# A change to a kernel

A Trainium2 kernel in Tile. Each change is traced through the code before it is run; then its result is given, and at the end why.

## The inputs

From the reference program:

~~~python
D_MODEL = 1024
BATCH = 1
SEQ = 512
DEPTH = 2
N_MIXERS = 2
N_A = (DEPTH + 1) // 2
N_B = DEPTH // 2
MLA_HEADS = 16
MLA_Q_RANK = 512
MLA_KV_RANK = 256
MLA_NOPE = 64
MLA_ROPE = 32
MLA_V = 64
MLA_IN = MLA_Q_RANK + MLA_KV_RANK + MLA_ROPE
DSA_HEADS = 16
DSA_KV_HEADS = 4
DSA_GROUP = DSA_HEADS // DSA_KV_HEADS
DSA_HEAD_DIM = 64
IDX_HEADS = 8
IDX_DIM = 64
TOPK_MAX = 256
DSA_IN = (DSA_HEADS * DSA_HEAD_DIM + 2 * DSA_KV_HEADS * DSA_HEAD_DIM
          + IDX_HEADS * IDX_DIM + IDX_DIM + IDX_HEADS)
MEM_LEN = 256
XA_HEADS = 4
XA_HEAD_DIM = D_MODEL // XA_HEADS
FFN_HIDDEN = -(-8 * D_MODEL // (3 * 256)) * 256
REL_BUCKETS = 32
REL_MAX_DIST = 128
Q_BLOCK = 128
ROPE_BASE = 10000.0
LN_EPS = 1e-5
RMS_EPS = 1e-6
ALPHA = (2 * DEPTH) ** 0.25
BETA = (8 * DEPTH) ** -0.25
kernel_name = "hybrid_mla_dsa_deepnorm_block"
gather_rows = jax.vmap(lambda table, idx: table[idx])
_drawn_inputs = setup_inputs
def setup_inputs(seed: int = 0) -> dict:
    key = jax.random.key(seed)
    ks = jax.random.split(key, 24)
    f32 = jnp.float32
    def w(k, shape, fan_in, scale=1.0):
        return jax.random.normal(k, shape, f32) * (fan_in ** -0.5) * scale
    x = jax.random.normal(ks[0], (BATCH, SEQ, D_MODEL), f32)
    mem = jax.random.normal(ks[1], (BATCH, MEM_LEN, D_MODEL), f32)
    offset = jax.random.randint(ks[2], (BATCH, 1), 0, 1024, dtype=jnp.int32)
    positions = (offset + jnp.arange(SEQ, dtype=jnp.int32)[None, :]).astype(jnp.int32)
    rel_bias = jax.random.normal(ks[3], (REL_BUCKETS, DSA_HEADS), f32) * 0.5
    return {
        "x": x,
        "mem": mem,
        "positions": positions,
        "rel_bias": rel_bias,
        "mla_w_in": w(ks[4], (N_A, D_MODEL, MLA_IN), D_MODEL),
        "mla_q_norm": 1.0 + 0.01 * jax.random.normal(ks[5], (N_A, MLA_Q_RANK), f32),
        "mla_w_uq": w(ks[6], (N_A, MLA_Q_RANK, MLA_HEADS * (MLA_NOPE + MLA_ROPE)), MLA_Q_RANK),
        "mla_kv_norm": 1.0 + 0.01 * jax.random.normal(ks[7], (N_A, MLA_KV_RANK), f32),
        "mla_w_ukv": w(ks[8], (N_A, MLA_KV_RANK, MLA_HEADS * (MLA_NOPE + MLA_V)), MLA_KV_RANK),
        "mla_w_o": w(ks[9], (N_A, MLA_HEADS * MLA_V, D_MODEL), MLA_HEADS * MLA_V, BETA),
        "dsa_w_in": w(ks[10], (N_B, D_MODEL, DSA_IN), D_MODEL),
        "dsa_w_o": w(ks[11], (N_B, DSA_HEADS * DSA_HEAD_DIM, D_MODEL), DSA_HEADS * DSA_HEAD_DIM, BETA),
        "xa_w_q": w(ks[12], (DEPTH, D_MODEL, D_MODEL), D_MODEL),
        "xa_w_kv": w(ks[13], (DEPTH, D_MODEL, 2 * D_MODEL), D_MODEL),
        "xa_w_o": w(ks[14], (DEPTH, D_MODEL, D_MODEL), D_MODEL, BETA),
        "ffn_w_in": w(ks[15], (DEPTH, D_MODEL, 2 * FFN_HIDDEN), D_MODEL),
        "ffn_w_down": w(ks[16], (DEPTH, FFN_HIDDEN, D_MODEL), FFN_HIDDEN, BETA),
        "ln_g": 1.0 + 0.01 * jax.random.normal(ks[17], (DEPTH, 3, D_MODEL), f32),
        "ln_b": 0.01 * jax.random.normal(ks[18], (DEPTH, 3, D_MODEL), f32),
    }
def setup_inputs(seed=0):
    import zlib
    import numpy as np
    out = dict(_drawn_inputs(seed))
    spreads = {}
    factors = {'mla_q_norm': 8.0, 'mla_kv_norm': 8.0}
    for name, (base, spread) in spreads.items():
        noise = np.random.default_rng([zlib.crc32(name.encode()), seed]).standard_normal(out[name].shape)
        drawn = base * np.exp(spread * noise) if base else spread * noise
        out[name] = __import__('jax').numpy.asarray(drawn.astype(out[name].dtype))
    for name, factor in factors.items():
        out[name] = (out[name] * factor).astype(out[name].dtype)
    return out
~~~

## The kernel

This version passes the check below. Parts that the changes do not touch are left out, as marked.

~~~python
import math
from contextlib import ExitStack
import numpy as np
import concourse.bass as bass
import concourse.tile as tile
from concourse import mybir
from concourse.masks import make_identity
from concourse._compat import with_exitstack
F32 = mybir.dt.float32
FR = mybir.dt.float32r
I32 = mybir.dt.int32
AF = mybir.ActivationFunctionType
ALU = mybir.AluOpType
AX = mybir.AxisListType
PSUM = bass.MemoryType.PSUM
DRAM = bass.MemoryType.DRAM
P = 128
S = 512
D = 1024
NT = S // P
NK = D // P
MEM = 256
FFN = 2816
NJ = FFN // P
FFN_GROUPS = ((0, 4), (4, 8), (8, 12), (12, 16), (16, 22))
NG = len(FFN_GROUPS) - 1
FS = FFN_GROUPS[NG][0] * P
ALPHA = 4.0 ** 0.25
LN_EPS = 1e-5
RMS_EPS = 1e-6
BIG = 2.0 ** 100
TOPK = 128
GW = 640
WARM = 8
INV_FREQ = [1.0, 0.5623413324356079, 0.3162277638912201, 0.17782793939113617,
# ... lines 36 to 38 left out
BUCKET_LO = [0, 1, 2, 3, 4, 5, 6, 7, 8, 9, 10, 11, 12, 13, 14, 15, 16, 19, 21, 24, 27, 31, 35, 40,
# ... lines 40 to 48 left out
    lo = np.array(BUCKET_LO, np.float32)
    hi = np.concatenate([lo[1:], [np.float32(3e38)]])
    lo[0] = -3e38
# ... lines 52 to 54 left out
    oh = ((d[None] >= lo[:, None]) & (d[None] < hi[:, None])).astype(np.float32)
    return c, oh
@with_exitstack
def tile_hybrid_mla_dsa_deepnorm_block(ctx: ExitStack, tc: tile.TileContext, A: dict, out: bass.AP):
    nc = tc.nc
    cp = ctx.enter_context(tc.tile_pool(name="cp", bufs=1))
    wp = ctx.enter_context(tc.tile_pool(name="wp", bufs=5))
    tp = ctx.enter_context(tc.tile_pool(name="tp", bufs=2))
    pp = ctx.enter_context(tc.tile_pool(name="pp", bufs=4, space=PSUM))
    dp = ctx.enter_context(tc.tile_pool(name="dp", bufs=1, space=DRAM))
    uid = [0]
    def nm(s):
        uid[0] += 1
        return f"{s}_{uid[0]}"
    def t2(dt=F32, shape=(P, 512)):
        return tp.tile(list(shape), dt, tag="t2", name=nm("t2"), bufs=37)
    def t8(dt=FR, shape=(P, 4, 512)):
        return tp.tile(list(shape), dt, tag="t8", name=nm("t8"), bufs=9)
    def small(n=1):
        return tp.tile([P, n], F32, tag="sm", name=nm("sm"), bufs=32)
    def bank(tag, shape=(P, 512)):
        return pp.tile(list(shape), F32, tag=tag, name=nm("ps"))
    def split(h, l, src, eng=None):
        nc.scalar.copy(h, src)
        (eng or nc.vector).tensor_tensor(l, src, h.bitcast(F32), op=ALU.subtract)
    def split_pe(h, l, ps):
        nc.scalar.copy(h, ps)
        nc.tensor.matmul(ps, identn, h, start=False, stop=True, skip_group_check=True)
        nc.scalar.copy(l, ps)
    def chunk(src, shape, eng=None):
        n = int(np.prod(shape[1:]))
        raw = wp.tile([P, 1024], F32, tag="raw", name=nm("raw"), bufs=4)
        nc.sync.dma_start(raw[:, :n], src)
        h = wp.tile([P, 1024], FR, tag="wh", name=nm("wh"))
        l = wp.tile([P, 1024], FR, tag="wl", name=nm("wl"))
        split(h[:, :n], l[:, :n], raw[:, :n], eng)
        if len(shape) == 2:
            return h[:, :n], l[:, :n]
        k = shape[1]
        return (h[:, :n].rearrange("p (k m) -> p k m", k=k), l[:, :n].rearrange("p (k m) -> p k m", k=k))
    def mm3(ps, st, mv, start, stop, more=False):
        nc.tensor.matmul(ps, st[0], mv[0], start=start, stop=False, skip_group_check=more)
        nc.tensor.matmul(ps, st[0], mv[1], start=False, stop=False, skip_group_check=more)
        nc.tensor.matmul(ps, st[1], mv[0], start=False, stop=stop, skip_group_check=more)
    ident = cp.tile([P, P], F32, name="ident")
    make_identity(nc, ident)
    warm = pp.tile([P, 512], F32, tag="b", name="warm")
    for _ in range(WARM):
        nc.tensor.matmul(warm[:, 0:P], ident, ident, start=True, stop=True)
    identr = cp.tile([P, P], FR, name="identr")
    nc.vector.tensor_copy(identr, ident)
    identn = cp.tile([P, P], FR, name="identn")
# ... lines 107 to 111 left out
    cst = cp.tile([P, 8], F32, name="cst")
    mhalf = cp.tile([P, 1], F32, name="mhalf")
    nc.gpsimd.memset(mhalf, -0.5)
    X = [None, None]
    def x_of(tt):
        return X[tt // 2][:, tt % 2]
    def load_x(src):
        for i in range(2):
            X[i] = t8(F32, (P, 2, D))
            nc.sync.dma_start(X[i], src[2 * P * i:2 * P * i + 2 * P, :].rearrange("(t p) d -> p t d", p=P))
    xsp = dp.tile([S, D], F32, name="xsp")
    scr = dp.tile([5, 16, P, GW], F32, name="scr")
    vscr = dp.tile([16, GW], F32, name="vscr")
    flag = cp.tile([1, 1], I32, name="flag")
    ones = cp.tile([P, 1], F32, name="ones")
    nc.gpsimd.memset(ones, 1.0)
    def hi_lo(src, rows, cols):
        res = []
        for op, arg in ((ALU.arith_shift_right, 16), (ALU.bitwise_and, 0xFFFF)):
            i_ = t2(I32)
            f_ = t2()
            nc.vector.tensor_scalar(i_[:rows, :cols], src, arg, None, op0=op)
            nc.vector.tensor_copy(f_[:rows, :cols], i_[:rows, :cols])
            res.append(f_)
        return res
    raw_x = [t8(F32) for _ in range(2)]
    raw_w = [wp.tile([P, 4, 256], F32, tag="raw", name=nm("raw"), bufs=4) for _ in range(2)]
    xr = A["xT"].rearrange("c p (k t) -> c p k t", k=2)
    wr = A["w_ckv"].rearrange("c p (k m) -> c p k m", k=4)
    for i in range(2):
        nc.sync.dma_start(raw_x[0][:, i], xr[0, :, i])
        nc.scalar.dma_start(raw_w[0][:, 2 * i:2 * i + 2], wr[0, :, 2 * i:2 * i + 2])
    nc.sync.dma_start(raw_x[0][:, 2:4], xr[1])
    nc.scalar.dma_start(raw_w[1], wr[1])
    nc.sync.dma_start(raw_x[1][:, 0:2], xr[2])
    nc.sync.dma_start(raw_x[1][:, 2:4], xr[3])
    NR, NC = 73, 7
    def general_bias():
        yield
        pn = t2(I32)
        for i in range(2):
# ... lines 153 to 170 left out
        with tc.If(r != 0):
            pk_, pq_ = t2(I32), tp.tile([P, NT], I32, tag="sm", name=nm("sm"), bufs=32)
# ... lines 173 to 216 left out
        for oh, (lo, hi) in zip(ohs, cols):
            nc.sync.dma_start(oh[0:32, 0:hi - lo], A["onehot"][:, lo:hi])
        yield
        for oh, (lo, hi) in zip(ohs, cols):
# ... lines 221 to 226 left out
    def bias_rows(h):
        dst = scr[0, h]
        nc.sync.dma_start(bass.AP(tensor=dst.tensor, offset=dst.offset, ap=[[GW + 1, P], [1, GW - 1]]),
                          vscr[h:h + 1, 0:GW - 1].broadcast_to((P, GW - 1)))
    def rstd_of(var, scale, eps):
        a = small()
        nc.gpsimd.tensor_scalar(a, var, scale, eps, op0=ALU.mult, op1=ALU.add)
        b = small()
        nc.gpsimd.tensor_tensor(b, a, mhalf, op=ALU.pow)
        return b
    def k_of(tiles, k):
        h, l = tiles[k // 4]
        return h[:, k % 4], l[:, k % 4]
    def load_ln(i, j):
        gb = t8(F32, (P, 2, D))
        nc.sync.dma_start(gb[:, 0], A["ln_g"][i, j:j + 1].broadcast_to((P, D)))
        nc.sync.dma_start(gb[:, 1], A["ln_b"][i, j:j + 1].broadcast_to((P, D)))
        return gb
    LASTS = (((0, 512), (512, 1024)), ((0, 704), (704, 1024)))
    TAIL = ((0, 256), (256, 512))
    class Norm:
        def __init__(self, gb, last=False, spill=False):
            self.gb, self.last, self.spill = gb, last, spill
            self.stats = {}
            self.XT = None if last else [(t8(), t8()) for _ in range(2)]
        def stat(self, tt, n, c0=0, c1=512):
            if tt not in self.stats:
                self.stats[tt] = small(24)
                self.ns = {**getattr(self, "ns", {}), tt: 0}
            i = self.ns[tt]
            self.ns[tt] += 1
            nc.vector.bn_stats(self.stats[tt][:, 6 * i:6 * i + 6], x_of(tt)[:, 512 * n + c0:512 * n + c1])
        def finish(self, tt):
# ... lines 260 to 288 left out
            if self.spill:
                nc.sync.dma_start(xsp[P * tt:P * tt + P, :], x_of(tt))
    def residual(ps, tt, n, first, c0=0, c1=512):
        x = x_of(tt)[:, 512 * n + c0:512 * n + c1]
        ps = ps[:, c0:c1]
        if first:
            nc.vector.scalar_tensor_tensor(x, x, ALPHA, ps, op0=ALU.mult, op1=ALU.add)
        else:
            nc.vector.tensor_tensor(x, x, ps, op=ALU.add)
    def out_proj(src, w, kc, norm, first):
        nk = 2 * kc
        for n in range(2):
            ws = [chunk(w(n, c), (P, 2, 512)) for c in range(kc)] if n else None
            if n == 0:
                ps = [bank("b") for _ in range(NT)]
                for c in range(kc):
                    wh, wl = chunk(w(n, c), (P, 2, 512))
                    for i in range(2):
                        k = 2 * c + i
                        sh, sl = src(k)
                        for tt in range(NT):
                            ts_ = slice(P * tt, P * tt + P)
                            mm3(ps[tt], (sh[:, ts_], sl[:, ts_]), (wh[:, i], wl[:, i]), k == 0, k == nk - 1)
                for tt in range(NT):
                    residual(ps[tt], tt, n, first)
                    if norm:
                        norm.stat(tt, n)
            else:
                for tt in range(NT):
                    ts_ = slice(P * tt, P * tt + P)
                    parts = TAIL if norm.last and tt == NT - 1 else ((0, 512),)
                    for c0, c1 in parts:
                        p1 = bank("b")
                        for k in range(nk):
                            sh, sl = src(k)
                            wh, wl = ws[k // 2]
                            mm3(p1[:, c0:c1], (sh[:, ts_], sl[:, ts_]), (wh[:, k % 2, c0:c1], wl[:, k % 2, c0:c1]), k == 0, k == nk - 1)
                        if tt and c0 == 0:
                            norm.finish(tt - 1)
                        residual(p1, tt, n, first, c0, c1)
                        norm.stat(tt, n, c0, c1)
                norm.finish(NT - 1)
    HALVES = ((0, 256), (256, 512))
    def proj(ps, w, XT, cols):
        for k in range(NK):
            xh, xl = k_of(XT, k)
            mm3(ps[:, cols[0]:cols[1]], (w[0][:, k], w[1][:, k]),
                (xh[:, cols[0]:cols[1]], xl[:, cols[0]:cols[1]]), k == 0, k == NK - 1)
    def proj_tiles(ws, XT, halves):
        pss = [bank("a") for _ in ws]
        if halves:
            for cols in HALVES:
                for ps, w in zip(pss, ws):
                    proj(ps, w, XT, cols)
        else:
            for ps, w in zip(pss, ws):
                proj(ps, w, XT, (0, 512))
        return pss
    class Softmax:
        def __init__(self, parts):
            self.parts = parts
            self.nb, self.sm = small(4), small(4)
        def exp(self, i, src, scale, in1=None):
            Sx, nb = self.parts[i], self.nb[:, i:i + 1]
            if in1 is not None:
                nc.vector.tensor_tensor_reduce(out=Sx, in0=src, in1=in1, op0=ALU.add, op1=ALU.min,
                                               scale=-scale, scalar=3e38, accum_out=nb)
                src, scale = Sx, -1.0
            else:
                nc.vector.tensor_reduce(nb, src, axis=AX.X, op=ALU.max)
                nc.vector.tensor_scalar(nb, nb, -scale, None, op0=ALU.mult)
            nc.scalar.activation(Sx, src, AF.Exp, bias=nb, scale=scale, accum_out=self.sm[:, i:i + 1])
        def bcast(self, dst):
            rc = small(4)
            nc.vector.reciprocal(rc, self.sm)
            nc.gpsimd.tensor_copy(dst, rc.unsqueeze(2).broadcast_to((P, 4, 64)))
            return self.parts
        def normalise(self):
            rc = small(4)
            nc.vector.reciprocal(rc, self.sm)
            for i, Sx in enumerate(self.parts):
                nc.vector.tensor_scalar(Sx, Sx, rc[:, i:i + 1], None, op0=ALU.mult)
            return self.parts
    def ts_of(tt):
        return slice(P * tt, P * tt + P)
    XT = [(t8(), t8()) for _ in range(2)]
# ... lines 375 to 377 left out
    def trig():
# ... lines 379 to 384 left out
        for _ in range(2):
# ... lines 386 to 390 left out
        MAGIC = 1.5 * 2.0 ** 23
# ... lines 392 to 410 left out
    TK, T0, T1 = t2(), t2(), t2()
# ... lines 412 to 414 left out
    for c in range(4):
        h, l = XT[c // 2]
        rx, rw = raw_x[c // 2], raw_w[c // 2]
        if c % 2 == 0:
            wh = wp.tile([P, 4, 256], FR, tag="wh", name=nm("wh"))
            wl = wp.tile([P, 4, 256], FR, tag="wl", name=nm("wl"))
        step = 1 if c == 0 else 2
# ... lines 422 to 443 left out
    steps = trig()
    def rms_t(ps, n, tt, g, dst):
        jk = t2()
        ss = small()
        nc.scalar.activation(jk[:, :n], ps[:, :n], AF.Square, accum_out=ss)
        rs = rstd_of(ss, 1.0 / n, RMS_EPS)
        cn = t2()
        nc.vector.scalar_tensor_tensor(cn[:, :n], ps[:, :n], rs, g, op0=ALU.mult, op1=ALU.mult)
        pt = bank("b", (P, 4, P))
        for k in range(n // P):
            nc.tensor.transpose(pt[:, k], cn[:, P * k:P * k + P], ident)
        ts_ = slice(P * tt, P * tt + P)
        split(dst[0][:, :, ts_], dst[1][:, :, ts_], pt[:, 0:n // P])
    MSC = 96.0 ** -0.5
    wts = {}
    V = {}
    OF = {}
# ... lines 461 to 469 left out
        ts_ = slice(P * kt, P * kt + P)
# ... lines 471 to 476 left out
        ps = bank("a")
# ... lines 478 to 506 left out
        pr, e = h // 2, h % 2
# ... lines 508 to 524 left out
        nc.vector.tensor_tensor(tq, pq, (T0, T1)[e], op=ALU.mult)
# ... lines 526 to 528 left out
    def mla_scores(h, q):
# ... lines 530 to 533 left out
        for qt in range(NT):
            n = P * (qt + 1)
            N = max(n, 256)
# ... lines 537 to 541 left out
    def mla_t(h, sx):
        pr, e = h // 2, h % 2
        if e == 0:
            OF[pr] = t2(), t2(F32, (P, 4, 2, 64))
        of, rb = OF[pr]
        Ss = sx.bcast(rb[:, :, e])
        PT = []
# ... lines 549 to 562 left out
        pr, e = h // 2, h % 2
        of, rb = OF[pr]
# ... lines 565 to 591 left out
    for h in range(16):
        PT = mla_t(h, Ss.pop(h))
# ... lines 594 to 600 left out
        if h == 0:
            next(table)
        else:
            bias_rows(h - 1)
    bias_rows(15)
    load_x(A["x"])
    def load_mem():
        m = []
        for c in range(2):
            raw = wp.tile([P, 4, 256], F32, tag="raw", name=nm("raw"), bufs=4)
            nc.sync.dma_start(raw, A["memT"][c])
            for i in range(2):
                h, l = t2(FR, (P, 2, 256)), t2(FR, (P, 2, 256))
                split(h, l, raw[:, 2 * i:2 * i + 2])
                m += [(h[:, 0], l[:, 0]), (h[:, 1], l[:, 1])]
        return m
    def xa_kv(i, hd, m):
        pk = bank("a", (P, 2, 256))
        for dt in range(2):
            wh, wl = chunk(A["xa_k"][i, 2 * hd + dt], (P, NK, P))
            for k in range(NK):
                mm3(pk[:, dt], (wh[:, k], wl[:, k]), m[k], k == 0, k == NK - 1)
        Kt = (t2(FR, (P, 2, 256)), t2(FR, (P, 2, 256)))
        split(Kt[0], Kt[1], pk)
        ws = [chunk(A["xa_v"][i, hd, c], (P, 4, 256)) for c in range(2)]
        pv = bank("a", (P, 2, 256))
        for mt in range(2):
            for k in range(NK):
                ms = slice(P * mt, P * mt + P)
                w = ws[k // 4]
                mm3(pv[:, mt], (m[k][0][:, ms], m[k][1][:, ms]), (w[0][:, k % 4], w[1][:, k % 4]), k == 0, k == NK - 1)
        Vt = (t2(FR, (P, 2, 256)), t2(FR, (P, 2, 256)))
        split(Vt[0], Vt[1], pv)
        return Kt, Vt
    def cross(i, XT, m, kv0):
        OT = []
        kvs = {0: kv0}
        def q_proj(hd):
            ws = [chunk(A["xa_q"][i, 2 * hd + dt], (P, NK, P)) for dt in range(2)]
            pq = proj_tiles(ws, XT, hd == 0)
            Q = []
            for dt in range(2):
                q = (t2(FR), t2(FR))
                split(q[0], q[1], pq[dt])
                Q.append(q)
            return Q
        def scores(hd, Q):
            Kt = kvs[hd][0]
            Sp = [t2(), t2()]
            sx = Softmax([Sp[qt // 2][:, 256 * (qt % 2):256 * (qt % 2) + 256] for qt in range(NT)])
            for qt in range(NT):
                ps = bank("b")
                ts_ = slice(P * qt, P * qt + P)
                for dt in range(2):
                    mm3(ps[:, 0:256], (Q[dt][0][:, ts_], Q[dt][1][:, ts_]), (Kt[0][:, dt], Kt[1][:, dt]), dt == 0, dt == 1)
                sx.exp(qt, ps[:, 0:256], 1.0 / 16.0)
            return sx
        def pv(hd, sx):
            Ss = sx.normalise()
            Vt = kvs[hd][1]
            PT = []
            for mb in range(2):
                pt = bank("a")
                for qt in range(NT):
                    nc.tensor.transpose(pt[:, P * qt:P * qt + P], Ss[qt][:, P * mb:P * mb + P], ident)
                p_ = (t2(FR), t2(FR))
                split(p_[0], p_[1], pt)
                PT.append(p_)
            for dt in range(2):
                po = bank("a")
                ds_ = slice(P * dt, P * dt + P)
                for mb in range(2):
                    mm3(po, (Vt[0][:, mb, ds_], Vt[1][:, mb, ds_]), PT[mb], mb == 0, mb == 1)
                o = (t2(FR), t2(FR))
                split(o[0], o[1], po)
                OT.append(o)
        Q = q_proj(0)
        for hd in range(4):
            Ss = scores(hd, Q)
            if hd < 3:
                Q = q_proj(hd + 1)
                kvs[hd + 1] = xa_kv(i, hd + 1, m)
            pv(hd, Ss)
        return OT
    def sp_operands(e, o):
        lo, hi = slice(0, 256), slice(256, 512)
        s12, s34 = t2(), t2()
        g = nc.gpsimd
        a11, oh, ol = t2(FR), t2(FR), t2(FR)
        split(a11[:, lo], a11[:, hi], e[:, lo])
        split(oh, ol, o)
        g.tensor_tensor(s12[:, lo], e[:, hi], o[:, hi], op=ALU.add)
        g.tensor_tensor(s12[:, hi], s12[:, lo], e[:, lo], op=ALU.subtract)
        g.tensor_tensor(s34[:, lo], e[:, lo], e[:, hi], op=ALU.subtract)
        g.tensor_tensor(s34[:, hi], o[:, lo], s12[:, hi], op=ALU.subtract)
        s12h, s12l, s34h, s34l = t2(FR), t2(FR), t2(FR), t2(FR)
        split(s12h, s12l, s12)
        split(s34h, s34l, s34)
        return {"A11": (a11[:, lo], a11[:, hi]), "A12": (oh[:, lo], ol[:, lo]), "A22": (oh[:, hi], ol[:, hi]),
                "S1": (s12h[:, lo], s12l[:, lo]), "S2": (s12h[:, hi], s12l[:, hi]),
                "S3": (s34h[:, lo], s34l[:, lo]), "S4": (s34h[:, hi], s34l[:, hi])}
    def sp_weights(src):
        r1, r2, r3 = t8(F32), t8(F32), t8(F32)
        nc.sync.dma_start(r1, src[:, 0:4])
        nc.sync.dma_start(r2, src[:, 4:8])
        def half(r, i):
            return r[:, 2 * i:2 * i + 2].rearrange("p a b -> p (a b)")
        B11, B12, B22, B21, T2, T3 = half(r1, 0), half(r1, 1), half(r2, 0), half(r2, 1), half(r3, 0), half(r3, 1)
        g = nc.gpsimd
        g.tensor_tensor(T3, B22, B12, op=ALU.subtract)
        g.tensor_tensor(B12, B12, B11, op=ALU.subtract)
        g.tensor_tensor(T2, B22, B12, op=ALU.subtract)
        return {"B11": B11, "T1": B12, "B22": B22, "B21": B21, "T2": T2, "T3": T3}
    def sp_steps(pairs, W, touched):
        c1, c2 = [bank("b"), bank("b")], [bank("b"), bank("b")]
        def radd(ps, tt, n):
            x = x_of(tt)[:, 512 * n:512 * n + 512]
            if (tt, n) in touched:
                nc.vector.tensor_tensor(x, x, ps, op=ALU.add)
            else:
                nc.vector.scalar_tensor_tensor(x, x, ALPHA, ps, op0=ALU.mult, op1=ALU.add)
                touched.add((tt, n))
        prods = (("A11", "B11", c1, True, (0, 0)), ("A12", "B21", c2, True, (0, 0)),
                 ("S2", "T2", c1, False, (0, 1)), ("S1", "T1", c2, True, (2, 1)),
                 ("S4", "B22", c2, False, (0, 1)), ("S3", "T3", c1, False, (2, 1)),
                 ("A22", "T4", c1, False, (2, 0)))
        for op, wn, ps, start, (t0, n) in prods:
            h = wp.tile([P, 1024], FR, tag="wh", name=nm("wh"))
            l = wp.tile([P, 1024], FR, tag="wl", name=nm("wl"))
            split(h, l, W[wn])
            if wn == "B21":
                nc.gpsimd.tensor_tensor(W["B21"], W["B21"], W["T2"], op=ALU.subtract)
                W["T4"] = W["B21"]
            yield
            for t in range(2):
                ts_ = slice(P * t, P * t + P)
                for i, pr in enumerate(pairs):
                    cs = slice(512 * i, 512 * i + 512)
                    mm3(ps[t], (pr[op][0][:, ts_], pr[op][1][:, ts_]), (h[:, cs], l[:, cs]),
                        start and i == 0, i == len(pairs) - 1, not start)
                radd(ps[t], t0 + t, n)
            yield
    def up_operands(XT):
        (b1h, b1l), (b2h, b2l) = XT
        lo, hi = slice(0, 256), slice(256, 512)
        ops = {"B11": [(b1h[:, k, lo], b1l[:, k, lo]) for k in range(4)],
               "B21": [(b2h[:, k, lo], b2l[:, k, lo]) for k in range(4)],
               "B22": [(b2h[:, k, hi], b2l[:, k, hi]) for k in range(4)],
               "T1": [], "T2": [], "T3": [], "T4": []}
        g = nc.gpsimd
        for kp in range(2):
            c1, c2 = slice(256 * kp, 256 * kp + 256), slice(512 + 256 * kp, 768 + 256 * kp)
            q = {n: t2(F32, (P, 2, 256)) for n in ("T1", "T2", "T3", "T4")}
            g.tensor_tensor(q["T1"], X[1][:, :, c1], X[0][:, :, c1], op=ALU.subtract)
            g.tensor_tensor(q["T3"], X[1][:, :, c2], X[1][:, :, c1], op=ALU.subtract)
            g.tensor_tensor(q["T2"], X[1][:, :, c2], q["T1"], op=ALU.subtract)
            g.tensor_tensor(q["T4"], X[0][:, :, c2], q["T2"], op=ALU.subtract)
            for n in ("T3", "T2", "T4", "T1"):
                pt = bank("b", (P, 2, 2, P))
                for k in range(2):
                    for tt in range(2):
                        nc.tensor.transpose(pt[:, k, tt], q[n][:, tt, P * k:P * k + P], ident)
                pt = pt.rearrange("p k t n -> p k (t n)")
                if n == "T1":
                    h, l = b1h[:, 2 * kp:2 * kp + 2, hi], b1l[:, 2 * kp:2 * kp + 2, hi]
                else:
                    h, l = t2(FR, (P, 2, 256)), t2(FR, (P, 2, 256))
                split(h, l, pt)
                ops[n] += [(h[:, k], l[:, k]) for k in range(2)]
        return ops
    def up_weights(src, W):
        r1, r2 = (wp.tile([P, 1024], F32, tag="raw", name=nm("raw"), bufs=4) for _ in range(2))
        lo, hi = slice(0, 512), slice(512, 1024)
        nc.sync.dma_start(r2, src[1])
        nc.sync.dma_start(r1, src[0])
        g = nc.gpsimd
        def km(a, c):
            return a[:, c].rearrange("p (k m) -> p k m", k=4)
        def both(r, names):
            h = wp.tile([P, 1024], FR, tag="wh", name=nm("wh"))
            l = wp.tile([P, 1024], FR, tag="wl", name=nm("wl"))
            split(h, l, r)
            for n, c in zip(names, (lo, hi)):
                W[n] = km(h, c), km(l, c)
        h, l = t2(FR), t2(FR)
        split(h, l, r2[:, hi])
        W["A22"] = km(h, lo), km(l, lo)
        g.tensor_tensor(r2[:, hi], r1[:, lo], r2[:, hi], op=ALU.add)
        g.tensor_tensor(r1[:, lo], r2[:, lo], r1[:, lo], op=ALU.subtract)
        yield
        both(r2, ("A11", "S1"))
        g.tensor_tensor(r2[:, lo], r2[:, hi], r2[:, lo], op=ALU.subtract)
        g.tensor_tensor(r2[:, hi], r1[:, hi], r2[:, lo], op=ALU.subtract)
        yield
        both(r2, ("S2", "S4"))
        yield
        both(r1, ("S3", "A12"))
        yield
    def up_block(W, prep, ops, steps):
        next(prep, None)
        pa, pc = bank("a"), bank("a")
        lo, hi = slice(0, 256), slice(256, 512)
        a, b, c = pa[:, lo], pc[:, hi], pc[:, lo]
        def prod(ps, w, x, start):
            for k in range(4):
                mm3(ps, (W[w][0][:, k], W[w][1][:, k]), ops[x][k], start and k == 0, k == 3, True)
        sg, t = t2(), t2()
        prod(a, "A11", "B11", True)
        nc.scalar.copy(sg[:, lo], a)
        prod(c, "S1", "T1", True)
        nc.scalar.copy(t[:, hi], c)
        next(steps, None)
        next(prep, None)
        prod(a, "S2", "T2", False)
        nc.scalar.copy(t[:, lo], a)
        prod(c, "S4", "B22", False)
        nc.vector.tensor_tensor(sg[:, hi], c, t[:, lo], op=ALU.add)
        next(steps, None)
        next(prep, None)
        prod(a, "S3", "T3", False)
        nc.vector.tensor_tensor(t[:, hi], a, t[:, hi], op=ALU.add)
        prod(b, "A12", "B21", True)
        nc.vector.tensor_tensor(sg[:, lo], b, sg[:, lo], op=ALU.add)
        next(steps, None)
        next(prep, None)
        nc.scalar.activation(sg, sg, AF.Silu)
        prod(a, "A22", "T4", False)
        nc.vector.tensor_tensor(sg[:, hi], t[:, hi], sg[:, hi], op=ALU.mult)
        nc.vector.tensor_tensor(sg[:, lo], a, sg[:, lo], op=ALU.mult)
        next(steps, None)
        return sg
    def ffn(i, XT, norm_of, between=None):
        touched = set()
        steps = iter(())
        def gate(pg, pu):
            sg = t2()
            nc.scalar.activation(sg, pg, AF.Silu)
            nc.vector.tensor_tensor(sg, pu, sg, op=ALU.mult)
            return sg
        def ahead(j):
            W = {}
            return W, up_weights(A["ffn_in"][i, j], W) if j < NJ else iter(())
        H = []
        for gi, (j0, j1) in enumerate(FFN_GROUPS):
            last = gi == len(FFN_GROUPS) - 1
            if between:
                next(between, None)
            pairs = []
            if not last:
                W = sp_weights(A["ffn_dg"][i, gi])
            for j in range(j0, j1, 2):
                if j == 0:
                    pss = proj_tiles([chunk(A["ffn_in"][i, jj, gu], (P, NK, P)) for jj in (j, j + 1) for gu in range(2)],
                                     XT, True)
                    W2, prep = ahead(2)
                    ops = up_operands(XT)
                    eo = [gate(pss[2 * jj], pss[2 * jj + 1]) for jj in range(2)]
                else:
                    eo = []
                    for jj in (j, j + 1):
                        now, (W2, prep) = (W2, prep), ahead(jj + 1)
                        for _ in now[1]:
                            pass
                        eo.append(up_block(now[0], prep, ops, steps))
                if last:
                    for sg in eo:
                        hh = (t2(FR), t2(FR))
                        split(hh[0], hh[1], sg)
                        H.append(hh)
                else:
                    pairs.append(sp_operands(*eo))
            if not last:
                steps = sp_steps(pairs, W, touched)
        norm = norm_of()
        out_proj(lambda k: H[k], lambda n, c: A["ffn_dl"][i, n, c], len(H) // 2, norm, False)
        return norm
    mem = load_mem()
    norm = Norm(load_ln(0, 0))
    out_proj(lambda k: OTs[k], lambda n, c: A["mla_o"][n, c], 4, norm, True)
    kv0 = xa_kv(0, 0, mem)
    OT = cross(0, norm.XT, mem, kv0)
    norm = Norm(load_ln(0, 1))
    out_proj(lambda k: OT[k], lambda n, c: A["xa_o"][0, n, c], 4, norm, True)
    norm = ffn(0, norm.XT, lambda: Norm(load_ln(0, 2), spill=True), general_bias())
    r = nc.values_load(flag[0:1, 0:1], engines=(mybir.EngineType.SP,), min_val=0, max_val=1)
    XT = norm.XT
    def stack_q(ps, QA, QB):
        nc.scalar.copy(QA[0:64], ps[0:64])
        nc.scalar.copy(QB[64:128], ps[64:128])
        nc.vector.tensor_tensor(QA[64:128], ps[0:64], QA[0:64].bitcast(F32), op=ALU.subtract)
        nc.vector.tensor_tensor(QB[0:64], ps[64:128], QB[64:128].bitcast(F32), op=ALU.subtract)
    def stack_q_pool(ps, QA, QB):
        f = t2()
        nc.scalar.copy(f, ps)
        nc.scalar.copy(QA[0:64], ps[0:64])
        nc.scalar.copy(QB[64:128], ps[64:128])
        nc.gpsimd.tensor_tensor(QA[64:128], f[0:64], QA[0:64].bitcast(F32), op=ALU.subtract)
        nc.gpsimd.tensor_tensor(QB[0:64], f[64:128], QB[64:128].bitcast(F32), op=ALU.subtract)
    wvs = [chunk(A["w_vi"][:, 264 * k0:264 * k1], (P, k1 - k0, 264)) for k0, k1 in ((0, 3), (3, 6), (6, 8))]
    VD = t8(FR, (P, 4, 4, P))
    wi = cp.tile([P, NT, 8], F32, name="wi")
    for tt in range(NT):
        pv = bank("a")
        ts_ = slice(P * tt, P * tt + P)
# ... lines 905 to 912 left out
    KIA, KIB = t2(FR), t2(FR)
# ... lines 914 to 942 left out
    MK = t8()
    nc.vector.tensor_copy(MK[:, 0, 0:256], mk0f[:, 0:256])
    masks[0] = MK[:, 0]
    def topk(qt, its):
        n = P * (qt + 1)
        acc = masks[qt]
        for it in its:
            m8 = tp.tile([P, 8], F32, tag="m8", name=nm("m8"), bufs=4)
            nc.vector.max(out=m8, in_=acc[:, :n])
            nc.vector.match_replace(out=acc[:, :n], in_to_replace=m8, in_values=acc[:, :n], imm_value=-3e38)
        if its[-1] < TOPK // 8 - 1:
            return
        mk = MK[:, qt]
        nc.vector.tensor_scalar(mk[:, :n], acc[:, :n], -2e38, -BIG, op0=ALU.is_gt, op1=ALU.mult)
        masks[qt] = mk
    todo = [(qt, [i]) for qt in range(1, NT) for i in range(TOPK // 8)]
    NTK, NTI = 5, 1
    KA, KB = [], []
    for j in range(2):
        for _ in range(2):
# ... lines 963 to 975 left out
    Q = []
    for j in range(8):
        for _ in range(min(NTK, len(todo))):
# ... lines 979 to 989 left out
    def dsa_scores(qt, g):
        n = P * (qt + 1)
        N = max(n, 256)
        ts_ = slice(P * qt, P * qt + P)
# ... lines 994 to 1005 left out
    def dsa_t(qt, g, sx):
        rb = t2(F32, (P, 4, 64))
        Ss = sx.bcast(rb)
        PT = []
# ... lines 1010 to 1020 left out
    def dsa_pv(qt, g, rb, PT):
        ts_ = slice(P * qt, P * qt + P)
# ... lines 1023 to 1028 left out
        OF = t2(F32, (P, 2, P))
# ... lines 1030 to 1041 left out
    LA = 12
    Ss, PT = {}, {}
    def run_s(i):
        if i < 16:
            Ss[i] = dsa_scores(*items[i])
    def run_t(i):
        PT[i] = dsa_t(*items[i], Ss.pop(i))
# ... lines 1049 to 1057 left out
        for _ in range(NTI):
# ... lines 1059 to 1065 left out
    OT = cross(1, norm.XT, mem, kv0)
# ... lines 1067 to 1069 left out
def _fm(w):
    k, m = w.shape
    return w.reshape(k // P, P, m // P, P).transpose(2, 1, 0, 3).reshape(m // P, P, k)
def _tm(w, kk, n):
    k, m = w.shape
    return w.reshape(k // (P * kk), kk, P, m // n, n).transpose(3, 0, 2, 1, 4).reshape(m // n, k // (P * kk), P, kk * n)
def _quarters(w):
    w = w.reshape(NG, 2, 2, P, 2, 512)
    q = [w[:, :, a, :, b].transpose(0, 2, 1, 3) for a, b in ((0, 0), (0, 1), (1, 1), (1, 0))]
    return np.concatenate(q, 2)
def layout(inputs):
    I = {k: np.asarray(v) for k, v in inputs.items()}
# ... lines 1082 to 1127 left out
def kernel(**inputs):
# ... lines 1129 to 1133 left out
    A = {k: nc.dram_tensor(f"in_{k}_dram", v.shape, mybir.dt.from_np(v.dtype), kind="ExternalInput").ap()
         for k, v in f.items()}
    out = nc.dram_tensor("out_0_dram", (S, D), F32, kind="ExternalOutput").ap()
# ... lines 1137 to 1141 left out
~~~

## The check

Each version is built for the chip and then run in the instruction-level simulator with its race detector on. The run must end, and the outputs must be finite and agree with the reference within bounds. A version can fail by a data race, a semaphore race, a deadlock, NaN or inf, wrong values, a read of memory that it has not written, or a refusal by the build. The simulator fills memory that was never written with NaN and refuses most reads of bytes that still belong to an earlier tile. Tile gives a tile its slot at its first write; tiles of one tag take their slots in the order in which the code first writes them, while other ready work may be reordered; a deadlock over slots is found when the kernel is built.

## Change 1, to the kernel above

~~~diff
--- before.py
+++ after.py
@@ -67,7 +67,7 @@
         uid[0] += 1
         return f"{s}_{uid[0]}"
     def t2(dt=F32, shape=(P, 512)):
-        return tp.tile(list(shape), dt, tag="t2", name=nm("t2"), bufs=37)
+        return tp.tile(list(shape), dt, tag="t2", name=nm("t2"), bufs=39)
     def t8(dt=FR, shape=(P, 4, 512)):
         return tp.tile(list(shape), dt, tag="t8", name=nm("t8"), bufs=9)
     def small(n=1):
@@ -83,7 +83,7 @@
         nc.scalar.copy(l, ps)
     def chunk(src, shape, eng=None):
         n = int(np.prod(shape[1:]))
-        raw = wp.tile([P, 1024], F32, tag="raw", name=nm("raw"), bufs=4)
+        raw = wp.tile([P, 1024], F32, tag="raw", name=nm("raw"), bufs=3)
         nc.sync.dma_start(raw[:, :n], src)
         h = wp.tile([P, 1024], FR, tag="wh", name=nm("wh"))
         l = wp.tile([P, 1024], FR, tag="wl", name=nm("wl"))
@@ -135,7 +135,7 @@
             res.append(f_)
         return res
     raw_x = [t8(F32) for _ in range(2)]
-    raw_w = [wp.tile([P, 4, 256], F32, tag="raw", name=nm("raw"), bufs=4) for _ in range(2)]
+    raw_w = [wp.tile([P, 4, 256], F32, tag="raw", name=nm("raw"), bufs=3) for _ in range(2)]
     xr = A["xT"].rearrange("c p (k t) -> c p k t", k=2)
     wr = A["w_ckv"].rearrange("c p (k m) -> c p k m", k=4)
     for i in range(2):
@@ -607,7 +607,7 @@
     def load_mem():
         m = []
         for c in range(2):
-            raw = wp.tile([P, 4, 256], F32, tag="raw", name=nm("raw"), bufs=4)
+            raw = wp.tile([P, 4, 256], F32, tag="raw", name=nm("raw"), bufs=3)
             nc.sync.dma_start(raw, A["memT"][c])
             for i in range(2):
                 h, l = t2(FR, (P, 2, 256)), t2(FR, (P, 2, 256))
@@ -682,23 +682,33 @@
                 kvs[hd + 1] = xa_kv(i, hd + 1, m)
             pv(hd, Ss)
         return OT
-    def sp_operands(e, o):
+    def sp_operands(e, o, ops):
         lo, hi = slice(0, 256), slice(256, 512)
-        s12, s34 = t2(), t2()
         g = nc.gpsimd
         a11, oh, ol = t2(FR), t2(FR), t2(FR)
         split(a11[:, lo], a11[:, hi], e[:, lo])
         split(oh, ol, o)
+        ops.update(A11=(a11[:, lo], a11[:, hi]), A12=(oh[:, lo], ol[:, lo]), A22=(oh[:, hi], ol[:, hi]))
+        yield
+        s12, s34 = t2(), t2()
         g.tensor_tensor(s12[:, lo], e[:, hi], o[:, hi], op=ALU.add)
         g.tensor_tensor(s12[:, hi], s12[:, lo], e[:, lo], op=ALU.subtract)
         g.tensor_tensor(s34[:, lo], e[:, lo], e[:, hi], op=ALU.subtract)
         g.tensor_tensor(s34[:, hi], o[:, lo], s12[:, hi], op=ALU.subtract)
+        yield
         s12h, s12l, s34h, s34l = t2(FR), t2(FR), t2(FR), t2(FR)
         split(s12h, s12l, s12)
         split(s34h, s34l, s34)
-        return {"A11": (a11[:, lo], a11[:, hi]), "A12": (oh[:, lo], ol[:, lo]), "A22": (oh[:, hi], ol[:, hi]),
-                "S1": (s12h[:, lo], s12l[:, lo]), "S2": (s12h[:, hi], s12l[:, hi]),
-                "S3": (s34h[:, lo], s34l[:, lo]), "S4": (s34h[:, hi], s34l[:, hi])}
+        ops.update(S1=(s12h[:, lo], s12l[:, lo]), S2=(s12h[:, hi], s12l[:, hi]),
+                   S3=(s34h[:, lo], s34l[:, lo]), S4=(s34h[:, hi], s34l[:, hi]))
+        yield
+    def h_operands(sgs):
+        for sg in sgs:
+            hh = (t2(FR), t2(FR))
+            split(hh[0], hh[1], sg)
+            H_of[0].append(hh)
+        yield
+    H_of = [None]
     def sp_weights(src):
         r1, r2, r3 = t8(F32), t8(F32), t8(F32)
         nc.sync.dma_start(r1, src[:, 0:4])
@@ -706,13 +716,19 @@
         def half(r, i):
             return r[:, 2 * i:2 * i + 2].rearrange("p a b -> p (a b)")
         B11, B12, B22, B21, T2, T3 = half(r1, 0), half(r1, 1), half(r2, 0), half(r2, 1), half(r3, 0), half(r3, 1)
-        g = nc.gpsimd
-        g.tensor_tensor(T3, B22, B12, op=ALU.subtract)
-        g.tensor_tensor(B12, B12, B11, op=ALU.subtract)
-        g.tensor_tensor(T2, B22, B12, op=ALU.subtract)
-        return {"B11": B11, "T1": B12, "B22": B22, "B21": B21, "T2": T2, "T3": T3}
+        def sums():
+            g = nc.gpsimd
+            g.tensor_tensor(T3, B22, B12, op=ALU.subtract)
+            yield
+            g.tensor_tensor(B12, B12, B11, op=ALU.subtract)
+            yield
+            g.tensor_tensor(T2, B22, B12, op=ALU.subtract)
+            yield
+            g.tensor_tensor(B21, B21, T2, op=ALU.subtract)
+            yield
+        return {"B11": B11, "T1": B12, "B22": B22, "B21": B21, "T2": T2, "T3": T3, "T4": B21}, sums()
     def sp_steps(pairs, W, touched):
-        c1, c2 = [bank("b"), bank("b")], [bank("b"), bank("b")]
+        cs_ = {}
         def radd(ps, tt, n):
             x = x_of(tt)[:, 512 * n:512 * n + 512]
             if (tt, n) in touched:
@@ -720,26 +736,29 @@
             else:
                 nc.vector.scalar_tensor_tensor(x, x, ALPHA, ps, op0=ALU.mult, op1=ALU.add)
                 touched.add((tt, n))
-        prods = (("A11", "B11", c1, True, (0, 0)), ("A12", "B21", c2, True, (0, 0)),
-                 ("S2", "T2", c1, False, (0, 1)), ("S1", "T1", c2, True, (2, 1)),
-                 ("S4", "B22", c2, False, (0, 1)), ("S3", "T3", c1, False, (2, 1)),
-                 ("A22", "T4", c1, False, (2, 0)))
-        for op, wn, ps, start, (t0, n) in prods:
-            h = wp.tile([P, 1024], FR, tag="wh", name=nm("wh"))
-            l = wp.tile([P, 1024], FR, tag="wl", name=nm("wl"))
-            split(h, l, W[wn])
-            if wn == "B21":
-                nc.gpsimd.tensor_tensor(W["B21"], W["B21"], W["T2"], op=ALU.subtract)
-                W["T4"] = W["B21"]
-            yield
-            for t in range(2):
-                ts_ = slice(P * t, P * t + P)
-                for i, pr in enumerate(pairs):
-                    cs = slice(512 * i, 512 * i + 512)
-                    mm3(ps[t], (pr[op][0][:, ts_], pr[op][1][:, ts_]), (h[:, cs], l[:, cs]),
-                        start and i == 0, i == len(pairs) - 1, not start)
-                radd(ps[t], t0 + t, n)
-            yield
+        def step(op, wn, c, start, t0, n):
+            hl = []
+            def weights():
+                h = wp.tile([P, 1024], FR, tag="wh", name=nm("wh"))
+                l = wp.tile([P, 1024], FR, tag="wl", name=nm("wl"))
+                split(h, l, W[wn])
+                hl.append((h, l))
+            def product():
+                if not cs_:
+                    cs_.update({q: [bank("b"), bank("b")] for q in (1, 2)})
+                h, l = hl[0]
+                for t in range(2):
+                    ts_ = slice(P * t, P * t + P)
+                    for i, pr in enumerate(pairs):
+                        cs = slice(512 * i, 512 * i + 512)
+                        mm3(cs_[c][t], (pr[op][0][:, ts_], pr[op][1][:, ts_]), (h[:, cs], l[:, cs]),
+                            start and i == 0, i == len(pairs) - 1, not start)
+                    radd(cs_[c][t], t0 + t, n)
+            return weights, product
+        return [step(*a) for a in (("A11", "B11", 1, True, 0, 0), ("A12", "B21", 2, True, 0, 0),
+                                   ("S2", "T2", 1, False, 0, 1), ("S1", "T1", 2, True, 2, 1),
+                                   ("S4", "B22", 2, False, 0, 1), ("S3", "T3", 1, False, 2, 1),
+                                   ("A22", "T4", 1, False, 2, 0))]
     def up_operands(XT):
         (b1h, b1l), (b2h, b2l) = XT
         lo, hi = slice(0, 256), slice(256, 512)
@@ -768,11 +787,14 @@
                 split(h, l, pt)
                 ops[n] += [(h[:, k], l[:, k]) for k in range(2)]
         return ops
-    def up_weights(src, W):
-        r1, r2 = (wp.tile([P, 1024], F32, tag="raw", name=nm("raw"), bufs=4) for _ in range(2))
-        lo, hi = slice(0, 512), slice(512, 1024)
+    def up_loads(src):
+        r1, r2 = (wp.tile([P, 1024], F32, tag="raw", name=nm("raw"), bufs=3) for _ in range(2))
         nc.sync.dma_start(r2, src[1])
         nc.sync.dma_start(r1, src[0])
+        return r1, r2
+    def up_weights(raws, W):
+        r1, r2 = raws
+        lo, hi = slice(0, 512), slice(512, 1024)
         g = nc.gpsimd
         def km(a, c):
             return a[:, c].rearrange("p (k m) -> p k m", k=4)
@@ -789,6 +811,7 @@
         g.tensor_tensor(r1[:, lo], r2[:, lo], r1[:, lo], op=ALU.subtract)
         yield
         both(r2, ("A11", "S1"))
+        yield
         g.tensor_tensor(r2[:, lo], r2[:, hi], r2[:, lo], op=ALU.subtract)
         g.tensor_tensor(r2[:, hi], r1[:, hi], r2[:, lo], op=ALU.subtract)
         yield
@@ -796,42 +819,10 @@
         yield
         both(r1, ("S3", "A12"))
         yield
-    def up_block(W, prep, ops, steps):
-        next(prep, None)
-        pa, pc = bank("a"), bank("a")
-        lo, hi = slice(0, 256), slice(256, 512)
-        a, b, c = pa[:, lo], pc[:, hi], pc[:, lo]
-        def prod(ps, w, x, start):
-            for k in range(4):
-                mm3(ps, (W[w][0][:, k], W[w][1][:, k]), ops[x][k], start and k == 0, k == 3, True)
-        sg, t = t2(), t2()
-        prod(a, "A11", "B11", True)
-        nc.scalar.copy(sg[:, lo], a)
-        prod(c, "S1", "T1", True)
-        nc.scalar.copy(t[:, hi], c)
-        next(steps, None)
-        next(prep, None)
-        prod(a, "S2", "T2", False)
-        nc.scalar.copy(t[:, lo], a)
-        prod(c, "S4", "B22", False)
-        nc.vector.tensor_tensor(sg[:, hi], c, t[:, lo], op=ALU.add)
-        next(steps, None)
-        next(prep, None)
-        prod(a, "S3", "T3", False)
-        nc.vector.tensor_tensor(t[:, hi], a, t[:, hi], op=ALU.add)
-        prod(b, "A12", "B21", True)
-        nc.vector.tensor_tensor(sg[:, lo], b, sg[:, lo], op=ALU.add)
-        next(steps, None)
-        next(prep, None)
-        nc.scalar.activation(sg, sg, AF.Silu)
-        prod(a, "A22", "T4", False)
-        nc.vector.tensor_tensor(sg[:, hi], t[:, hi], sg[:, hi], op=ALU.mult)
-        nc.vector.tensor_tensor(sg[:, lo], a, sg[:, lo], op=ALU.mult)
-        next(steps, None)
-        return sg
     def ffn(i, XT, norm_of, between=None):
         touched = set()
-        steps = iter(())
+        H_of[0] = []
+        lo, hi = slice(0, 256), slice(256, 512)
         def gate(pg, pu):
             sg = t2()
             nc.scalar.activation(sg, pg, AF.Silu)
@@ -839,38 +830,95 @@
             return sg
         def ahead(j):
             W = {}
-            return W, up_weights(A["ffn_in"][i, j], W) if j < NJ else iter(())
-        H = []
-        for gi, (j0, j1) in enumerate(FFN_GROUPS):
-            last = gi == len(FFN_GROUPS) - 1
-            if between:
-                next(between, None)
-            pairs = []
-            if not last:
-                W = sp_weights(A["ffn_dg"][i, gi])
-            for j in range(j0, j1, 2):
-                if j == 0:
-                    pss = proj_tiles([chunk(A["ffn_in"][i, jj, gu], (P, NK, P)) for jj in (j, j + 1) for gu in range(2)],
-                                     XT, True)
-                    W2, prep = ahead(2)
-                    ops = up_operands(XT)
-                    eo = [gate(pss[2 * jj], pss[2 * jj + 1]) for jj in range(2)]
-                else:
-                    eo = []
-                    for jj in (j, j + 1):
-                        now, (W2, prep) = (W2, prep), ahead(jj + 1)
-                        for _ in now[1]:
-                            pass
-                        eo.append(up_block(now[0], prep, ops, steps))
-                if last:
-                    for sg in eo:
-                        hh = (t2(FR), t2(FR))
-                        split(hh[0], hh[1], sg)
-                        H.append(hh)
-                else:
-                    pairs.append(sp_operands(*eo))
-            if not last:
-                steps = sp_steps(pairs, W, touched)
+            return (W, up_weights(raws.pop(j), W)) if j < NJ else (W, iter(()))
+        raws = {}
+        pss = proj_tiles([chunk(A["ffn_in"][i, jj, gu], (P, NK, P)) for jj in (0, 1) for gu in range(2)], XT, True)
+        for j in (2, 3):
+            raws[j] = up_loads(A["ffn_in"][i, j])
+        ops = up_operands(XT)
+        eo = [gate(pss[2 * jj], pss[2 * jj + 1]) for jj in range(2)]
+        W, prep = ahead(2)
+        for _ in prep:
+            pass
+        group = {j0: gi for gi, (j0, j1) in enumerate(FFN_GROUPS)}
+        queue, ready, pairs, post, sums = [], [], [], iter(()), iter(())
+        pairs = [{}]
+        post = sp_operands(*eo, pairs[0])
+        Wd, dsums = sp_weights(A["ffn_dg"][i, 0])
+        eo = []
+        ordered = ExitStack()
+        ordered.enter_context(tc.manual_schedule(engines={mybir.EngineType.PE, mybir.EngineType.DVE,
+                                                          mybir.EngineType.Activation, mybir.EngineType.Pool}))
+        def weights():
+            if queue:
+                w, p = queue.pop(0)
+                w()
+                ready.append(p)
+        def product():
+            if ready:
+                ready.pop(0)()
+        for j in range(2, NJ):
+            first = False
+            if j in group:
+                gi, first = group[j], True
+                if between:
+                    next(between, None)
+                queue += sp_steps(pairs, Wd, touched)
+                sums, pairs = dsums, []
+                if gi < NG:
+                    Wd, dsums = sp_weights(A["ffn_dg"][i, gi])
+            if j + 2 < NJ:
+                raws[j + 2] = up_loads(A["ffn_in"][i, j + 2])
+            Wn, prep = ahead(j + 1)
+            pa, pc = bank("a"), bank("a")
+            a, b, c = pa[:, lo], pc[:, hi], pc[:, lo]
+            def prod(ps, w, x, start):
+                for k in range(4):
+                    mm3(ps, (W[w][0][:, k], W[w][1][:, k]), ops[x][k], start and k == 0, k == 3, True)
+            sg, t = t2(), t2()
+            next(prep, None)
+            next(sums, None)
+            prod(a, "A11", "B11", True)
+            nc.scalar.copy(sg[:, lo], a)
+            weights()
+            prod(c, "S1", "T1", True)
+            nc.scalar.copy(t[:, hi], c)
+            next(prep, None)
+            prod(a, "S2", "T2", False)
+            nc.scalar.copy(t[:, lo], a)
+            prod(c, "S4", "B22", False)
+            nc.vector.tensor_tensor(sg[:, hi], c, t[:, lo], op=ALU.add)
+            next(prep, None)
+            weights()
+            next(post, None)
+            product()
+            next(post, None)
+            if first:
+                next(sums, None)
+                next(sums, None)
+            prod(a, "S3", "T3", False)
+            nc.vector.tensor_tensor(t[:, hi], a, t[:, hi], op=ALU.add)
+            prod(b, "A12", "B21", True)
+            nc.vector.tensor_tensor(sg[:, lo], b, sg[:, lo], op=ALU.add)
+            next(prep, None)
+            nc.scalar.activation(sg, sg, AF.Silu)
+            prod(a, "A22", "T4", False)
+            nc.vector.tensor_tensor(sg[:, hi], t[:, hi], sg[:, hi], op=ALU.mult)
+            nc.vector.tensor_tensor(sg[:, lo], a, sg[:, lo], op=ALU.mult)
+            next(post, None)
+            product()
+            next(prep, None)
+            eo.append(sg)
+            W = Wn
+            if j >= FFN_GROUPS[NG][0]:
+                post, eo = h_operands(eo), []
+            elif j % 2:
+                pairs.append({})
+                post, eo = sp_operands(*eo, pairs[-1]), []
+        for _ in post:
+            pass
+        ordered.close()
+        H = H_of[0]
         norm = norm_of()
         out_proj(lambda k: H[k], lambda n, c: A["ffn_dl"][i, n, c], len(H) // 2, norm, False)
         return norm
~~~

### Trace

**1. Hunks.**
- `t2`: `bufs` 37→39, +4096 B per partition.
- Tag `raw` at four sites: 4→3 slots of 4096 B, −4096 B.
- `sp_operands` becomes a three-stage generator filling a dict; `h_operands` and `H_of` are new.
- `sp_weights`: the Pool sums are deferred into `sums()`, and `T4` aliases `B21`.
- `sp_steps` returns seven (weights, product) pairs; its four `b` banks are created at the first product.
- `up_loads` is split off; `up_weights` gains a fifth `yield`.
- `up_block` is inlined into a loop j=2..21 under `tc.manual_schedule` for PE, DVE, ACT and Pool. SP is not listed.

**2. Space.** +4096 −4096 = 0 B, so the SBUF total is unchanged.

**3. Is `W` complete before use?** `up_weights` has five segments: A22 plus two Pool ops, `both(r2, ("A11", "S1"))`, two Pool ops, `both(r2, ("S2", "S4"))`, `both(r1, ("S3", "A12"))`. The body holds five `next(prep, None)`, all before `W = Wn`. Block 2 is drained by `for _ in prep`. `raws` is filled for 2 and 3, then j+2 = 4..21, and popped for 2, then 3..21; `ahead(22)` pops nothing. Every key exists when read.

**4. Are the operand dicts filled before the products?**
- j=2: three `next(post)` fill `pairs[0]`.
- End of j=3: `pairs.append({})` and a new `post`.
- j=4: `sp_steps` captures that list before `pairs` is rebound. The first `next(post, None)` precedes the first `product()` and sets A11, A12, A22. The third sets S1..S4, first needed at j=5.
- j=16: `post` is pair (14,15), consumed the same way; `eo` is empty, and `h_operands` then runs for 16..21, the last through `for _ in post`.

`H` ends with six entries, matching 22−16.

**5. Order of sums against splits, group 0.**
- j=4: `T3 = B22 − B12`; split B11; split B21; product A11; `B12 −= B11`; `T2 = B22 − B12`; product A12.
- j=5: `B21 −= T2`; split T2; split T1; products S2, S1.
- j=6: split B22, T3; products S4, S3.
- j=7: split T4; product A22; the second `weights()` and `product()` find empty lists.

T3 reads B12 before its overwrite. B21 is split before it becomes T4, a write-after-read on one tile that Tile orders. `r3` is written (T3, T2) before either half is read. `sums, pairs = dsums, []` takes the previous group's generator before `dsums` is rebound. At j=16, `gi < NG` is false and group 3 finishes at j=19. The arithmetic equals the old sequence.

**6. Can `raw` lock with 3 slots?** First writes run r2(2), r1(2), r2(3), r1(3), r2(4), r1(4). r1(3) needs a slot of block 2, which the pre-loop drain frees. In trip j, r2(j+1), r1(j+1) and r2(j+2) hold the three slots. r1(j+2) takes the slot of r2(j+1), freed at the fourth `next(prep)`, and is first read at the start of trip j+1. No instruction of trip j reads block j+2. Elsewhere `chunk` frees each `raw` at its split, and `raw_w` holds two. No cycle forms.

**7. `wh`/`wl`, 5 slots, fixed engine order.** Trip 5 starts with three tiles of the current `W`.
- First `weights()`: 4 live.
- `prod(c, "S1"...)` frees one, the next A11/S1 takes one: 4.
- S4 frees one, the second `weights()` takes one: 4.
- A product, S3 and A12 free two; the next S2/S4 makes 3; the last product and the final segment leave 3.

The peak of 4 fits, and each freeing matmul is traced before the split that takes the slot.

**8. `t8`, 9 slots.** `XT` (4, read through `ops` until j=21), `X` (2) and `Wd` (3) make 9. At j=4 group 1's `nc.sync.dma_start(r1, src[:, 0:4])` has no slot. Old r1 frees at the T1 split (j=5), old r3 at the T3 split (j=6), old r2 at the T4 split (j=7). New r1 and r2 take the first two. New r3 is first written at j=8 by `next(sums, None)`, after j=7.

Do the stalled loads hold back `up_loads` of block 6, traced after them and needed in trip 5? In strict trace order on SP, r2 would need trip 6 and trip 5 would need block 6, which is a cycle. SP is absent from `engines={...}`, the tags differ, and Tile may reorder other ready work, so block 6's loads can go first. That omission closes the cycle.

**9. `t2`, 39 slots.** Trip 6 is the fullest: `ops` 12, the old pairs' `oh, ol, s34h, s34l` 8, `e, o` 2, A22 current and next 4, `sg, t` 2, total 28. Stage one adds 3 and stage two adds 2, giving 33. Then `e, o`, `t` and the current A22 go (28), and stage three adds 4 (32). Trip 4 peaks at 30. Whether the eight `mem` tiles stay live through `ffn(0)` is decided in lines left out after the DSA part. The printed tiles leave six slots spare.

**10. PSUM.** Tag `a`: `pa, pc` per trip, 2 of 4. Tag `b`: four banks per group, c2 last read at j=6 and c1 at j=7, before the next group's first product at j=8. `prod(b, "A12", "B21", True)` shares `pc` with `c`. The Trainium skill, "PSUM — Partial Sum Buffer", states that a first matmul clears the written-bits of the whole bank, on the 32-partition quadrants that it writes, but not its data. `c` finishes accumulating at S4 and is read into `sg[:, hi]` earlier, so nothing is lost. `start=True` for S1 on c2 follows `radd` of A12 from trip 4. Same-bank accesses by two engines are serialised by Tile.

**11. Engines and removed waits.** The Pool ops touch only SBUF tiles on identical partitions, and the PSUM readers take one PSUM input each. The removed `up_block` held no explicit waits; Tile regenerates them from tile accesses.

**12. `between`.** The old loop called `next(between, None)` five times. The new one calls it at j=4, 8, 12 and 16, four times, and the first only passes the leading `yield`. Three segments of `general_bias` now run instead of up to four. Its remaining yields and the write of `flag`, read by `nc.values_load(flag[0:1, 0:1]...)`, are in lines left out, so no fault follows from the printed lines.

**13. Weighing.** No printed line gives a certain fault. The possible ones, in the order met: a slot deadlock at build (steps 8 and 9), then an unwritten `flag` (step 12). The riskiest new access is group 1's weight load at j=4 into a full `t8` tag. It is closed by the `tc.manual_schedule(engines={...})` line leaving SP free to reorder. The forecast is a pass.

Verdict before the run: it passes the check (chance of passing: 66 in 100).

### Result

The version deadlocked.

~~~text
DeadlockException: Deadlock detected!
Tile t8_1093_5103 (needed by I-5106, InstDMACopy from kernel.py::715) is waiting for a slot of tag 't8' of pool 'tp' (bufs=9); all of that tag's slots are held by t8_1052_4832, t8_1053_4833, t8_1092_5102, t8_656_2520, t8_657_2522, t8_934_4126, t8_935_4127, t8_936_4128, t8_937_4129.
Tile raw_1095_5107 (needed by I-5110, InstDMACopy from kernel.py::793) is waiting for a slot of tag 'raw' of pool 'wp' (bufs=3); all of that tag's slots are held by raw_1078_4981, raw_1079_4982, raw_1096_5108.
If the tiles on a line above must be live at the same time, raise bufs= for their tag or give some of them another tag.
  line 1185, in kernel: with tile.TileContext(nc) as tc:
~~~

## Trying a fix

The first line names t8_1093, the next group's `r2`, for which I-5106 at line 715 finds no slot. Its nine holders are the four `XT` tiles (934 to 937), the two `X` tiles (656, 657), the current group's `r1` and `r2` (1052, 1053) and the next group's `r1` (1092). The current `r3` is missing. Step 8 counted it as held, but its first write is now T3, in the first `next(sums, None)`, traced after `sp_weights` for the next group has issued both loads. So `r3` queues behind t8_1093. That load waits for an old tile's last split; T3, and the splits of T2 and T1, wait for `r3`. Deferring the sums into `sums()` set this off. The raw line (1078, 1079, 1096; bufs=3) belongs to the stalled trip. A repair must write `r3` before the next loads. Issuing those after the existing `next(sums, None)` does so without moving any sum.

~~~diff
--- before.py
+++ after.py
@@ -866,6 +866,4 @@
                 queue += sp_steps(pairs, Wd, touched)
                 sums, pairs = dsums, []
-                if gi < NG:
-                    Wd, dsums = sp_weights(A["ffn_dg"][i, gi])
             if j + 2 < NJ:
                 raws[j + 2] = up_loads(A["ffn_in"][i, j + 2])
@@ -879,4 +877,6 @@
             next(prep, None)
             next(sums, None)
+            if first and gi < NG:
+                Wd, dsums = sp_weights(A["ffn_dg"][i, gi])
             prod(a, "A11", "B11", True)
             nc.scalar.copy(sg[:, lo], a)
~~~

T3 now takes the ninth slot. The next `r1`, `r2` and `r3` take those freed by the T1, T3 and T4 splits of the following trips, which come before the next group starts. `queue` has captured the old `Wd`, and no total changes. The stalled loads sit on SP, where the message shows that raw_1096 passed t8_1093. Remaining risks are `t2` pressure if `mem` stays live, and the one fewer `next(between, None)`, which may leave `flag` unwritten. A pass is somewhat more likely than not. Chance of passing: 66 in 100.

The patched version passed the check.

The run confirms that moving the `sp_weights` call is enough under the check; the patched version was not run on a chip. The patch cures the fault for the check: old `r3` is written before the next loads. It gives up only the earlier place of those loads in the code. Tracing `next(sums, None)` above the call should serve too, but it was not run. The sentence above that a repair "must write `r3` before the next loads" is too strict: a tag of its own for `r3`, as the message suggests, would also take it out of this order. That was not run either. The forecast's other risks did not show: three `raw` slots, 39 `t2` slots and four `next(between, None)` calls pass. The lines that decide on `mem` and `flag` are left out, so only the run supports this for them.

## Why change 1 failed

The deciding rule stands in the description of the check: a tile gets its slot at its first write, and tiles of one tag are first written in code order. A later tile of the tag therefore cannot be passed by an earlier-needed one whose first write is traced after it.

In the original kernel `sp_weights` wrote T3 directly after its own loads, ahead of the next group's. Block 5's later Pool ops sit behind T3 in the manual order, which is why `raw` stalls as well.

On a chip. The build stops while the instructions are being ordered, so no program exists and nothing reaches a chip.

The trace in hindsight. Step 8 went wrong where it says "`XT` (4, read through `ops` until j=21), `X` (2) and `Wd` (3) make 9." Step 5 had placed the first write of `r3` at j=4, and the loop traces `sp_weights` above `next(sums, None)`. The count on entry is 8, so new `r1` does get a slot. Step 8 tested only the order on SP. Reordering there did occur, but it cannot pass the order within a tag.

Step 6's release "at the fourth `next(prep)`" is never reached in trip 4 of the failing version; with the cycle gone, three slots suffice in the patched version. Step 13 named the right load and closed it with a line that does not close it. Its "No printed line gives a certain fault" is false, since the printed loop order gives the cycle.

Step 12's four `next(between, None)` calls are counted correctly, and the patched version passes with them.

To carry over. When a change moves a tile's first write later in the code, as into a generator or closure, or moves another tile's ahead of it, count a tag's slots by first writes in code order, not by `tile()` calls. Check that no later tile of that tag is written first while its slot depends on the deferred write.
